# A change to a kernel

A Trainium2 kernel in raw Bass. Each change is traced through the code before it is run; then its result is given, and at the end why.

## The inputs

From the reference program:

~~~python
D_MODEL = 1024
BATCH = 1
SEQ = 512
DEPTH = 2
CTX_LEN = 256
GRID_W = 64
N_MOD = 6
RMS_EPS = 1e-6
NEG_INF = -1e30
D_POOL = D_MODEL // 2
POOL_WINDOWS = (2, 4, 8, 16)
D_POOL_GROUP = D_POOL // len(POOL_WINDOWS)
NA_HEAD_DIM = 64
D_NA = D_MODEL - D_POOL
NA_HEADS = D_NA // NA_HEAD_DIM
WIN_R = 8
WIN_C = 16
D_IN_EVEN = D_POOL + 3 * D_NA
RW_HEAD = 64
RW_HEADS = D_MODEL // RW_HEAD
DECAY_LORA = 64
AAA_LORA = 64
GATE_LORA = 128
GN_EPS = 64e-5
D_FF = 4 * D_MODEL
MEM_LEN = 256
HEAD_DIM = 64
N_CONV_GROUPS = 6
CONV_CH = N_CONV_GROUPS * HEAD_DIM
CONV_WIDTH = 31
N_Q_HEADS = 6
N_KV_HEADS = 2
SWA_Q = N_Q_HEADS * HEAD_DIM
SWA_KV = N_KV_HEADS * HEAD_DIM
WINDOW = 128
BLOCK = 128
N_MEM_HEADS = 4
MEM_W = N_MEM_HEADS * HEAD_DIM
D_MIX = CONV_CH + SWA_Q + MEM_W
D_IN = 2 * CONV_CH + SWA_Q + 2 * SWA_KV + MEM_W
D_FF_2 = 2816
ROPE_THETA = 10000.0
EPS = 1e-6
_drawn_inputs = setup_inputs
def setup_inputs(seed=0):
    out = dict(first_inputs(seed))
    for name, value in second_inputs(seed + 1).items():
        if name != "x":
            out[name + "_2"] = value
    return out
def setup_inputs(seed=0):
    import zlib
    import numpy as np
    out = dict(_drawn_inputs(seed))
    spreads = {}
    factors = {'ev_rpb': 8.0,
     'rw_w1': 8.0,
     'rw_w2': 8.0,
     'rw_a0': 3.79,
     'rw_a1': 4.809,
     'rw_a2': 4.802,
     'rw_kk': 3.08,
     'rw_lnb': 8.0,
     'ffn1_norm_2': 4.893,
     'mix_norm_2': 4.823,
     'conv_b_2': 2.883,
     'conv_ln_g_2': 4.988,
     'conv_ln_b_2': 5.543,
     'swa_q_norm_2': 8.0,
     'swa_k_norm_2': 8.0,
     'swa_sinks_2': 50.472,
     'mem_norm_2': 8.0,
     'mem_q_norm_2': 8.0,
     'mem_k_norm_2': 8.0,
     'ffn2_norm_2': 5.398}
    for name, (base, spread) in spreads.items():
        noise = np.random.default_rng([zlib.crc32(name.encode()), seed]).standard_normal(out[name].shape)
        drawn = base * np.exp(spread * noise) if base else spread * noise
        out[name] = jnp.asarray(drawn.astype(out[name].dtype))
    for name, factor in factors.items():
        out[name] = (out[name] * factor).astype(out[name].dtype)
    return out
~~~

## The kernel

This version passes the check below. Parts that the changes do not touch are left out, as marked.

~~~python
from collections import defaultdict
from contextlib import ExitStack
import numpy as np
import concourse.bass as bass
from concourse import mybir
P = 128
D = 1024
KD = D // P
LAT = 512
CTX = 256
TOK = LAT + CTX
FF1 = 4096
# ... lines 13 to 15 left out
C = 64
CHUNKS = TOK // C
CTX_CHUNKS = CTX // C
PAIRS = KD
NEG = -1e30
UNIT = KD * TOK
PANEL = KD * COLS
POOL_WINDOWS = (2, 4, 8, 16)
TAPS = 31
# ... lines 25 to 41 left out
def pack_panels(a):
# ... lines 43 to 76 left out
    heads = a["rw_wv"][0].reshape(D, PAIRS, 2, C)
# ... lines 78 to 84 left out
    for l in range(2):
# ... lines 86 to 88 left out
        conv, gate = w[:, 0:384].reshape(D, 3, P), w[:, 384:768].reshape(D, 3, P)
        q = w[:, 768:1152].reshape(D, 6, C)[:, Q_ORDER, :].reshape(D, 3, P)
        add(np.concatenate([q[:, 0], q[:, 1], q[:, 2], w[:, 1152:1280]], 1))
        add(np.concatenate([w[:, 1408:1664], conv[:, 0], gate[:, 0]], 1))
        add(np.concatenate([conv[:, 1], gate[:, 1], conv[:, 2], gate[:, 2]], 1))
# ... lines 94 to 200 left out
def build_program(nc, panels, vecs, consts, x_in, c_in, mem_in, pool_w, bias, pos, window_in, out, x_save):
    npanels = panels.shape[0]
    with ExitStack() as ctx:
# ... lines 204 to 206 left out
        def sem(name):
            if name not in sems:
                sems[name] = ctx.enter_context(nc.semaphore(name))
            return sems[name]
        arena = sb("arena", [P, 5 * UNIT + RING * PANEL])
# ... lines 212 to 214 left out
        square = sb("square", [P, 2, TOK])
# ... lines 216 to 222 left out
        ps = ctx.enter_context(nc.psum_tensor("ps", [P, 8, 512], F32))
# ... lines 224 to 257 left out
        sig = square[:, :, 0:LAT]
# ... lines 259 to 319 left out
        V = area(X0, CHUNKS, PAIRS, C)
        R = area(H0, KD, LAT)
        decay_in, a_in = area(H0 + KD * LAT, TOK), area(H0 + KD * LAT + TOK, TOK)
        gate_in = area(H0 + KD * LAT + 2 * TOK, LAT)
        LORA_SLOT = 3
        lora2 = area(RING0 + LORA_SLOT * PANEL, 3, D)
        k_sum = area(RING0 + LORA_SLOT * PANEL + 3 * D, LAT)
        y_pair = area(RING0 + LORA_SLOT * PANEL + 3 * D + LAT, LAT)
# ... lines 328 to 333 left out
        BLOCK = CHUNKS * C
        SET = 8 * BLOCK + 2 * LAT
# ... lines 336 to 348 left out
        v_turned = area(RING0 + SET + 2 * BLOCK + 4 * TOK, LAT)
        assert all(SET + 2 * BLOCK + 4 * TOK + LAT <= n for _, n in WORK)
        f_cs = square[:, 1, :]
        HALF = CHUNKS // 2
        E_HALF = float(np.exp(-0.5))
        JOBS = 2 * PAIRS
        GRAMS = CHUNKS // 2
        INVERSE = GRAMS + 2
        FEATURE_SLOTS = ((9, "norm"), (12, "decay"), (15, "rate"))
        ROOT_SLOT = 10
        EXPONENT_SLOT = 18
        KEY_SLOT = 21
        SLOTS = [(i, b) for i in range(INVERSE + 1 + 3 * (LEVELS - 1))
                 for b in range(2 if i == INVERSE - 1 or i > INVERSE else 1)]
        def last_level(d, h):
            first, second = C // 2 * d, C // 2 * (1 - d)
            of, to = slice(first, first + C // 2), slice(second, second + C // 2)
            return slice(C * h + of.start, C * h + of.stop), slice(C * h + to.start, C * h + to.stop), of, to
        def chunk_order(d):
            ctx_first = list(range(LAT // C, CHUNKS))
            lat = list(range(LAT // C))
            return ctx_first + lat if d == 0 else ctx_first[::-1] + lat[::-1]
        def two_banks(b, n=TOK):
            return ps[:, b:b + 2, :].rearrange("p a b -> p (a b)")[:, 0:n]
        def job_steps(e):
# ... lines 374 to 379 stand in the diff
                        e["prepare"](t - 1, slot, b)
                    if 0 <= t - 2 and slot > 2 and k < 3 * CHUNKS:
                        e[("state_in", "solve", "state_out")[k % 3]](t - 2, k // 3)
                        k += 1
                assert t < 2 or k == 3 * CHUNKS
                if t >= 3 and t % 2 == 1:
                    e["readout"]((t - 3) // 2)
        def model(e):
            e["load"]()
            e["norm_mod"](0, 0)
            e["mod"](0, 0, 4)
            e["gains"](0, 0)
            e["even_in"]()
            e["gains"](0, 1)
            e["attention"](even_units(), None)
            e["project"](2, SEG2, Y, Z, "attn")
            e["post"](Z, 0, 1)
            e["norm_mod"](0, 2)
            e["mlp"](SEG2, True)
            e["post"](Y, 0, 3)
            e["gains"](1, 0)
            e["gains"](1, 1)
            e["norm_mod"](1, 0)
# ... lines 403 to 408 stand in the diff
            e["mlp"](SEG1, False)
            e["post"](Y, 1, 3)
            for l in range(2):
                e["norm_vec"](0, LAT, "ffn1_norm", l, X)
                if l == 0:
                    e["tables"]()
                e["swiglu"]()
                e["half_step"]()
                e["norm_vec"](LAT, TOK, "mem_norm", l, X)
                e["norm_vec"](0, LAT, "mix_norm", l, X)
                e["mix_in"](l)
                e["attention"](conformer_units(l), l)
                e["conv"](l)
                e["project"](2, SEG1, Y, None, "attn")
                e["norm_vec"](0, LAT, "ffn2_norm", l, X)
                e["swiglu"]()
                e["half_step"]()
                e["norm_vec"](0, LAT, "final_norm", l, X)
            e["store"]()
        block = ctx.enter_context(nc.Block())
        def counting():
            n = defaultdict(int)
            def more(name, k=1):
                n[name] += k
                return n[name]
            def one(name):
                n[name] += 1
                return 1
            return n, more, one
        @block.sync
        def _(sp):
            n, more, one = counting()
            ends = []
            def load_panel(tiles, width=PANEL):
                p = len(ends)
                if p >= RING:
                    if ends[p - RING] > 0:
                        sp.wait_ge(sem("tile_done"), ends[p - RING])
                sp.dma_start(arena[:, RING0 + (p % RING) * PANEL:RING0 + (p % RING) * PANEL + width],
# ... lines 448 to 450 left out
            def load():
                sp.dma_start(raw_c[:, :, :], c_in).then_inc(sem("small_in"), 16)
                sp.dma_start(vec[:, :], vecs).then_inc(sem("small_in"), 16)
                sp.dma_start(X, x_in).then_inc(sem("x_in"), 16)
                load_panel(1)
                sp.dma_start(const[:, :], consts).then_inc(sem("const_in"), 16)
# ... lines 457 to 468 left out
            def project(count, segs, src, dest, ready):
                for _ in range(count):
                    load_panel(4 * len(segs))
            def mlp(segs, beside):
                for step, _ in enumerate(mlp_steps(len(FF1_GROUPS))):
                    if beside and step in MOD_STEPS:
                        mod(1, 2 * (step - MOD_STEPS[0]), 2 * (step - MOD_STEPS[0]) + 2)
                    for _ in range(2):
                        load_panel(4 * len(segs))
            def swiglu():
                for kind, g in mlp_steps(len(FF2_GROUPS)):
                    if kind == "up":
                        for _ in range(FF2_GROUPS[g] // 2):
                            load_panel(4)
                    else:
                        for _ in range(2):
                            load_panel(4, FF2_GROUPS[g] * COLS)
            def odd_in():
                load_panel(5)
                for _ in range(2):
                    load_panel(8)
                for _ in range(2):
                    load_panel(CHUNKS)
                load_panel(0, 3 * D)
# ... lines 493 to 499 stand in the diff
                    load_panel(tiles)
            def store():
                if 10 * KD > 0:
                    sp.wait_ge(sem("x_chunk"), 10 * KD)
                sp.dma_start(out, X[:, :, 0:LAT]).then_inc(sem("stored"), 16)
# ... lines 505 to 512 stand in the diff
        def _(pool):
            n, more, one = counting()
            def load():
                pool.dma_start(pool_wb, pool_w).then_inc(sem("pool_w"), 16)
                pool.memset(ones[:, :], 1.0).then_inc(sem("ones"), one("ones"))
            def conv_taps(l):
                n["tap_product"] += len(POOL_CHANNELS)
                for tap in range(1, TAPS):
                    for c in POOL_CHANNELS:
                        pool.wait_ge(sem("tap_product"), more("tap_product"))
                        if n["pool_tap"] - len(POOL_CHANNELS) + 1 > 0:
                            pool.wait_ge(sem("pool_tap"), n["pool_tap"] - len(POOL_CHANNELS) + 1)
                        pool.tensor_tensor(conv_y[:, c, :], conv_y[:, c, :], tap_product[c], ALU.add).then_inc(
                            sem("pool_tap"), one("pool_tap"))
            def attention(units, l):
                if l is not None:
                    conv_taps(l)
                heads = []
                for u, unit in enumerate(units):
                    h = unit["bias_head"]
# ... lines 533 to 545 left out
            def odd_in():
# ... lines 547 to 558 left out
            def prepare(j, i, b):
# ... lines 560 to 568 left out
                    pair = slice(2 * (i - 1), 2 * i)
                    mask_couplings(j, 0, sets[d]["xt"], pair)
                elif i == INVERSE:
                    if (LEVELS - 1) * j > 0:
                        pool.wait_ge(sem("first_product"), 2 * (LEVELS - 1) * j)
                    mask_couplings(j, 1, f_am, slice(0, CHUNKS))
                elif INVERSE < i <= INVERSE + 3 * (LEVELS - 3):
                    level, q = divmod(i - INVERSE - 1, 3)
                    if q == 1 and b == 0:
                        pool.wait_ge(sem("first_product"), 2 * ((LEVELS - 1) * j + level + 1))
                        mask_couplings(j, level + 2, f_am, slice(0, CHUNKS))
            def odd_out():
                if PAIRS > 0:
                    pool.wait_ge(sem("r_out"), PAIRS)
                pool.dma_start(X[:, :, 0:LAT], x_save).then_inc(sem("x_back"), 16)
                pool.dma_start(X[:, :, LAT:TOK], mem_in).then_inc(sem("mem_in"), 16)
            def tables():
                if 4 * KD > 0:
                    pool.wait_ge(sem("x_chunk"), 4 * KD)
                pool.dma_start(pos_i.bitcast(I32), pos).then_inc(sem("pos"), 16)
                pool.dma_start(window, window_in).then_inc(sem("pos"), 16)
# ... lines 590 to 596 stand in the diff
            n, more, one = counting()
            def panel():
                p = n["panel"]
                n["panel"] += 1
                pe.wait_ge(sem(f"panel{p % RING}"), 16 * (p // RING + 1))
                return ring[p % RING]
            def tile():
                if n["tile"] - 3 > 0:
                    pe.wait_ge(sem("tile_free"), n["tile"] - 3)
                n["tile"] += 1
                return ps[:, (n["tile"] - 1) % 4, :]
            def accumulate(dest, left, right, nk=KD, ready=None):
                for k in range(nk):
                    if ready:
                        pe.wait_ge(sem(ready), more(ready))
                    ins = pe.matmul(dest, left(k), right(k), start=(k == 0), stop=(k == nk - 1))
                ins.then_inc(sem("tile_done"), one("tile_done"))
            def columns(w, ms, src, segs, nk=KD, ready=None):
                for m in ms:
                    for a, b in segs:
                        accumulate(tile()[:, 0:b - a], lambda k: w[:, k, m * P:(m + 1) * P],
                                   lambda k: src[:, k, a:b], nk, ready)
                        ready = None
            def rows(w, lo, width, src, tok, cols, ready=None):
                for t in tok:
                    accumulate(tile()[:, 0:width], lambda k: src[:, k, t * P:(t + 1) * P],
                               lambda k: w[:, k, cols:cols + width], KD, ready)
                    ready = None
            def sums(lhs, count, lo, hi, src="square"):
# ... lines 626 to 628 left out
                for c in range(count):
                    if src == "square":
                        pe.wait_ge(sem("square"), more("square"))
                    for a, b, bank in norm_banks(lo, hi):
                        right = square[:, n["sq"] % 2, a - lo:b - lo] if src == "square" else conv_y[:, c, :]
                        ins = pe.matmul(ps[:, bank, 0:b - a], lhs, right, start=(c == 0), stop=(c == count - 1))
                    n["sq"] += src == "square"
# ... lines 636 to 640 left out
            def mod(i, lo, hi):
                for j in range(lo, hi, 2):
# ... lines 643 to 647 left out
                    for b in range(2):
                        pe.wait_ge(sem("tile_free"), done - 1 + b)
                        bank = tile()
                        for m in range(4):
                            ins = pe.transpose(bank[:, 2 * m:2 * m + 2], square[0:2, b, m * P:(m + 1) * P], ident[0:2, 0:2])
                        ins.then_inc(sem("tile_done"), one("tile_done"))
            def norm_mod(i, which):
                sums(ones[:, :], KD, 0, TOK if (i, which) != (1, 2) else LAT)
                n["source"] = "h_act"
            def norm_vec(lo, hi, name, l, src):
                sums(ones[:, :], KD, lo, hi)
                n["source"] = "h_dve"
            def post(src, i, which):
                sums(ones[:, :], KD, 0, TOK if i == 0 else LAT)
# ... lines 662 to 716 left out
            def project(count, segs, src, dest, ready):
# ... lines 718 to 722 left out
                for _ in range(count):
                    columns(panel(), range(4), src, segs)
            def mlp(segs, beside):
# ... lines 726 to 737 left out
            def swiglu():
# ... lines 739 to 751 left out
            def odd_in():
# ... lines 753 to 781 left out
            def features(j, i):
                p, d = divmod(j, 2)
                for at_slot, what in FEATURE_SLOTS:
                    if at_slot != i or (what == "norm" and d == 1):
                        continue
                    for bank, (a, b) in zip((4, 5), SEG2):
                        if n["feature_pe"] - 1 > 0:
                            pe.wait_ge(sem("feature_read"), n["feature_pe"] - 1)
                        if what == "norm":
                            pe.wait_ge(sem("key_square"), more("key_square"))
                            left, right = head_ones, square[:, 0, a:b]
# ... lines 793 to 798 left out
            def prepare(j, i, b):
# ... lines 800 to 875 left out
            def state_in(j, s):
# ... lines 877 to 885 left out
            def solve(j, s):
# ... lines 887 to 893 left out
                if c < LAT // C:
                    if n["y"] > 0:
                        pe.wait_ge(sem("y_read"), n["y"])
# ... lines 897 to 899 left out
            def state_out(j, s):
                d = j % 2
                S, c = sets[d], chunk_order(d)[s]
                pe.wait_ge(sem("update"), more("update"))
                if s < CHUNKS - 1:
                    for h in range(2):
                        ins = pe.matmul(ps[half(h), 6, 2 * C:3 * C], S["bkn"][:, c, half(h)], S["uv"][:, c, h, :],
                                        start=True, stop=True)
                    ins.then_inc(sem("to_state"), one("to_state"))
                if c < LAT // C:
                    for h in range(2):
                        ins = pe.matmul(ps[half(h), 7, 0:C], S["uv"][:, c, h, :], S["gram"][:, c, h, :],
                                        start=False, stop=True)
                    ins.then_inc(sem("y"), one("y"))
            def readout(p):
                pe.wait_ge(sem("read_dve"), more("read_dve"))
                n["read_dve"] += 2
                pe.matmul(ps[:, 0, :], head_ones, y_pair, start=True, stop=True).then_inc(sem("read_pe"), one("read_pe"))
                pe.matmul(ps[:, 1, :], head_ones, R[:, p, :], start=True, stop=True)
                for c in range(LAT // C):
                    for h in range(2):
                        pe.matmul(ps[half(h), 2, c * C:(c + 1) * C], V[half(1 - h), c, p, :],
                                  ccol("ident2", 0, C)[half(1 - h), :], start=True, stop=True)
# ... lines 923 to 929 stand in the diff
                for t in range(2):
                    accumulate(tile()[:, 0:CTX], lambda k: H[:, k, LAT + t * P:LAT + (t + 1) * P],
                               lambda k: w[:, k, CTX:2 * CTX])
                columns(panel(), range(4), H, SEG1, ready="h_dve")
                w = panel()
                columns(w, range(2), H, SEG1)
                for u in range(MIX_TILES):
                    if u < 6:
                        if u == 2:
                            w = panel()
                        columns(w, [(u + 2) % 4], H, SEG1)
                    else:
                        if u == 6:
                            w = panel()
                        rows(w, 0, P, H, [u - 6], 0)
                    if u < 8:
                        sums(head_ones, 1, 0, LAT if u < 6 else CTX)
                    if 1 <= u <= 4:
                        pe.wait_ge(sem("normed"), more("normed"))
                        if n["rotated"] > 0:
                            pe.wait_ge(sem("rotated_read"), n["rotated"])
                        pe.matmul(ps[:, 5, :], rotate, q2[:, u - 1, :], start=True, stop=True).then_inc(sem("rotated"), one("rotated"))
            def conv(l):
                pe.wait_ge(sem("tapped"), more("tapped"))
                sums(ones[:, :], 3, 0, LAT, "conv")
                sums(ones[:, :], 3, 0, LAT)
# ... lines 956 to 962 stand in the diff
            n, more, one = counting()
            sigmoid_used = [0, 0]
            def load():
                act.wait_ge(sem("small_in"), 32)
                act.activation(silu_c[:, :, :], raw_c[:, :, :], ACT.Sigmoid).then_inc(sem("sigmoid_c"), one("sigmoid_c"))
                n["source"] = "load"
            def squares(src, count, lo, hi, ready):
                if sigmoid_used[-1] > 0:
                    act.wait_ge(sem("tile_free"), sigmoid_used[-1])
                for c in range(count):
                    ready(c)
                    if n["sq"] - 1 + n["plain_sums"] > 0:
                        act.wait_ge(sem("summed"), n["sq"] - 1 + n["plain_sums"])
                    act.activation(square[:, n["sq"] % 2, 0:hi - lo], src(c), ACT.Square).then_inc(sem("square"), one("square"))
                    n["sq"] += 1
                act.wait_ge(sem("var"), more("var"))
                act.activation(rstd[:, 0:hi - lo], rstd[:, 0:hi - lo], ACT.Sqrt).then_inc(sem("std"), one("std"))
            def source():
                kind = n["source"]
                if kind == "load":
                    act.wait_ge(sem("x_in"), 16)
# ... lines 984 to 991 left out
            def norm_mod(i, which):
                hi = TOK if (i, which) != (1, 2) else LAT
                squares(lambda c: X[:, c, 0:hi], KD, 0, hi, source())
                act.wait_ge(sem("gains"), more("gains")) if which == 0 and i == 0 else None
                if (i, which) != (0, 0):
                    if 1 + 1 if i == 0 else 4 > 0:
                        act.wait_ge(sem("gains"), 1 + 1 if i == 0 else 4)
                for c in range(KD):
                    act.wait_ge(sem("scaled"), more("scaled"))
                    for v, (a, b) in enumerate(((0, LAT), (LAT, TOK))):
                        if b <= hi:
                            ins = act.activation(H[:, c, a:b], H[:, c, a:b], ACT.Identity,
                                                 bias=mod_col(i, 3 * (which // 2), v, c), scale=gain[:, i, which, v, c:c + 1])
# ... lines 1005 to 1007 left out
            def norm_vec(lo, hi, name, l, src):
# ... lines 1009 to 1019 left out
            def conv_tap(l, tap):
                for c in POOL_CHANNELS:
                    w, src = vcol(f"conv_w{l}", c * TAPS + tap), conv_in[:, c, tap:tap + LAT]
                    if tap == 0:
                        ins = act.activation(conv_y[:, c, :], src, ACT.Identity, bias=vcol(f"conv_b{l}", c), scale=w)
                    else:
                        if tap > 1:
                            act.wait_ge(sem("pool_tap"), more("pool_tap"))
                        ins = act.activation(tap_product[c], src, ACT.Identity, scale=w)
# ... lines 1029 to 1031 left out
            def attention(units, l):
                base = n["unit"]
                for i in range(len(units) + 2):
# ... lines 1035 to 1046 left out
                    if i >= 2:
# ... lines 1048 to 1052 left out
                        act.copy(probsT[:, u % 2, 0:w], turned_ps(w)).then_inc(sem("turned_copy"), one("turned_copy"))
                n["unit"] += len(units)
            def project(count, segs, src, dest, ready):
# ... lines 1056 to 1058 left out
            def post(src, i, which):
                hi = TOK if i == 0 else LAT
                nseg = n["last"]
                base = n["tile"] - KD * nseg
                squares(lambda c: src[:, c, 0:hi], KD, 0, hi, lambda c: act.wait_ge(sem("tile_free"), base + nseg * (c + 1)))
                n["x_chunk"] += KD
                n["source"] = "x_chunk"
            def mlp(segs, beside):
# ... lines 1067 to 1073 left out
                                    act.wait_ge(sem("tile_done"), n["tile"] + 1)
# ... lines 1075 to 1077 left out
            def swiglu():
# ... lines 1079 to 1086 left out
                            act.wait_ge(sem("tile_done"), n["tile"] + 1)
# ... lines 1088 to 1091 left out
            def half_step():
                n["x_chunk"] += KD
                n["source"] = "x_chunk"
            def odd_in():
# ... lines 1096 to 1101 left out
                act.activation(decay_in, square[:, 0, :], ACT.Tanh).then_inc(sem("lora"), one("lora"))
                act.copy(a_in, square[:, 1, :]).then_inc(sem("lora"), one("lora"))
# ... lines 1104 to 1108 left out
            def features(j, i):
                p, d = divmod(j, 2)
                for at_slot, what in FEATURE_SLOTS:
                    if at_slot != i or (what == "norm" and d == 1):
                        continue
                    if what == "norm":
                        act.wait_ge(sem("feature_dve"), more("feature_dve"))
                        for a, b in SEG2:
                            act.activation(square[:, 0, a:b], f_kk[:, a:b], ACT.Square).then_inc(
                                sem("key_square"), one("key_square"))
                        for bank, (a, b) in zip((4, 5), SEG2):
                            act.wait_ge(sem("feature_pe"), more("feature_pe"))
                            act.copy(rstd[:, a:b], ps[:, bank, 0:b - a]).then_inc(sem("feature_read"), one("feature_read"))
# ... lines 1122 to 1141 left out
            def prepare(j, i, b):
                p, d = divmod(j, 2)
                S = sets[d]
                if 1 <= i <= GRAMS:
# ... lines 1146 to 1148 left out
                    act.copy(S["bkn"][:, c:c + 2, :], bank[:, P:3 * P].rearrange("p (a b) -> p a b", a=2))
                    act.copy(f_x[:, c:c + 2, :], bank[:, 0:P].rearrange("p (a b) -> p a b", a=2)).then_inc(
# ... lines 1151 to 1154 left out
                        sem("values_read"), one("values_read"))
                elif i > INVERSE and (i - INVERSE - 1) % 3 == 0:
                    act.wait_ge(sem("first_product"), more("first_product"))
                    if i == INVERSE + 1 + 3 * (LEVELS - 2):
                        for h in range(2):
                            _, to_rows, _, _ = last_level(d, h)
                            ins = act.copy(f_y1[to_rows, b * HALF:(b + 1) * HALF, 0:C // 2],
                                           ps[to_rows, b, 0:HALF * C // 2].rearrange("p (c t) -> p c t", t=C // 2))
                        ins.then_inc(sem("first_copied"), one("first_copied"))
                        return
                    act.copy(f_y1[:, b * HALF:(b + 1) * HALF, :], chunked(ps[:, b, 0:HALF * C])).then_inc(
                        sem("first_copied"), one("first_copied"))
            def solve(j, s):
                d = j % 2
                S, c = sets[d], chunk_order(d)[s]
                act.wait_ge(sem("solved"), more("solved"))
                for h in range(2):
                    ins = act.copy(S["uv"][half(h), c, h, :], ps[half(h), 6, C:2 * C])
                ins.then_inc(sem("update"), one("update"))
            def readout(p):
                act.wait_ge(sem("read_pe"), more("read_pe", 2))
# ... lines 1176 to 1182 stand in the diff
                act.wait_ge(sem("angle"), more("angle"))
                act.activation(rope[:, 1, :], rope_tmp[:, 0, :], ACT.Sin).then_inc(sem("sine"), one("sine"))
                act.activation(rope[:, 0, :], rope_tmp[:, 0, :], ACT.Sin, scale=0.5).then_inc(sem("sine"), one("sine"))
            def mix_in(l):
                mem, heads = n["tile"], n["tile"] + 4
                gates = heads + 6
                for u in range(MIX_TILES):
                    if u in (1, 3, 5):
                        act.wait_ge(sem("tile_done"), gates + u + 1)
                        act.activation(conv_y[:, u // 2, :], ps[:, (gates + u) % 4, :], ACT.Sigmoid).then_inc(
                            sem("sigmoid"), one("sigmoid"))
                    if u < 8:
                        src = q2[:, u, :] if u < 6 else mk2[:, u - 6, :]
                        copied = heads + u + 1 if u < 6 else mem + u - 6 + 1
                        squares(lambda c: src, 1, 0, LAT if u < 6 else CTX, lambda c: act.wait_ge(sem("tile_free"), copied))
                n["tile"] += 4 + 12 + LAT // P
            def conv(l):
                act.wait_ge(sem("tapped"), more("tapped"))
                n["plain_sums"] += 3
                n["var"] += 1
                squares(lambda c: conv_y[:, c, :], 3, 0, LAT, lambda c: act.wait_ge(sem("centred"), more("centred")))
                for c in range(3):
                    act.wait_ge(sem("conv_z"), more("conv_z"))
                    act.activation(sig[:, c % 2, :] if c < 2 else rstd[:, 0:LAT], conv_y[:, c, :], ACT.Sigmoid).then_inc(sem("conv_sigmoid"), one("conv_sigmoid"))
# ... lines 1207 to 1213 stand in the diff
            n, more, one = counting()
            def settle(ins):
                ins.then_inc(sem("own"), one("own"))
                dve.wait_ge(sem("own"), n["own"])
            def tile():
                dve.wait_ge(sem("tile_done"), more("tile_done"))
                n["tile"] += 1
                return ps[:, (n["tile"] - 1) % 4, :]
            def load():
                dve.wait_ge(sem("small_in"), 32)
                settle(dve.tensor_scalar(omka[:, :], vcol("ka", 0, KD), -1.0, 1.0, ALU.mult, ALU.add))
                dve.wait_ge(sem("sigmoid_c"), more("sigmoid_c"))
                dve.tensor_tensor(silu_c[:, :, :], silu_c[:, :, :], raw_c[:, :, :], ALU.mult).then_inc(sem("silu"), one("silu"))
            def mod(i, lo, hi):
                for j in range(lo, hi):
                    if j % 2 == 0:
                        for r in range(2):
                            dve.tensor_copy(square[0:2, r, 0:COLS], tile()[0:2, :]).then_inc(
                                sem("tile_free"), one("tile_free"))
                    bank = tile()
                    b = vcol(f"ada_b{i}", 4 * j, 4)
# ... lines 1235 to 1237 left out
            def gains(i, part):
                if n["tile"] > 0:
                    dve.wait_ge(sem("tile_free"), n["tile"])
                for which in ((0,), (1, 2, 3))[part]:
                    for v in range(2):
                        g = vcol(f"norm_g{i}{which}", 0, KD)
                        chunk = (1, 2, 4, 5)[which]
                        m = mod_sb[:, i, v, chunk * KD:(chunk + 1) * KD]
                        ins = dve.scalar_tensor_tensor(gain[:, i, which, v, :], m, 0.0 if which % 2 else 1.0, g, ALU.add,
# ... lines 1247 to 1256 left out
            def norm_mod(i, which):
                hi = TOK if (i, which) != (1, 2) else LAT
# ... lines 1259 to 1262 left out
            def norm_vec(lo, hi, name, l, src):
# ... lines 1264 to 1273 left out
            def even_in():
# ... lines 1275 to 1279 left out
                for g, w in enumerate(POOL_WINDOWS):
# ... lines 1281 to 1283 left out
                    src, width = u, 1
                    while width < w:
                        dest = s0 if src is not s0 else s1
                        m = 792 - 2 * width + 1
                        settle(dve.tensor_tensor(dest[:, 0:m], src[:, 0:m], src[:, width:width + m], ALU.add))
                        src, width = dest, 2 * width
                    edge = ccol("pool_edge", 2 * (w // 2 - 1), w)
                    diff = Y[:, 4 + g, :]
                    for a, b, o in parts:
                        ins = dve.tensor_scalar(diff[:, a:b], src[:, o - w // 2:o - w // 2 + b - a], 1.0 / w, None, ALU.mult)
# ... lines 1294 to 1313 left out
            def conv_tap(l, tap):
                for c in DVE_CHANNELS:
                    w, src = vcol(f"conv_w{l}", c * TAPS + tap), conv_in[:, c, tap:tap + LAT]
                    if tap == 0:
                        ins = dve.tensor_scalar(conv_y[:, c, :], src, w, vcol(f"conv_b{l}", c), ALU.mult, ALU.add)
                    else:
                        dve.wait_ge(sem("tap"), n["tap"] - len(DVE_CHANNELS) + 1)
                        ins = dve.scalar_tensor_tensor(conv_y[:, c, :], src, w, conv_y[:, c, :], ALU.mult, ALU.add)
# ... lines 1322 to 1366 left out
            def project(count, segs, src, dest, ready):
# ... lines 1368 to 1375 left out
            def post(src, i, which):
                streams = ((0, LAT), (LAT, TOK)) if i == 0 else ((0, LAT),)
                hi = streams[-1][1]
                r = inverse_root(KD, 0, hi, 1.0 / D, 1e-6)
                if (i, which) == (1, 1):
                    dve.wait_ge(sem("x_back"), 16)
                for c in range(KD):
                    for v, (a, b) in enumerate(streams):
                        ins = dve.scalar_tensor_tensor(src[:, c, a:b], src[:, c, a:b], gain[:, i, which, v, c:c + 1],
                                                       r[:, a:b], ALU.mult, ALU.mult)
                    ins.then_inc(sem("gated"), one("gated"))
                for c in range(KD):
                    dve.wait_ge(sem("gated"), n["gated"] - KD + c + 1)
                    dve.tensor_tensor(X[:, c, 0:hi], X[:, c, 0:hi], src[:, c, 0:hi], ALU.add).then_inc(sem("x_chunk"), one("x_chunk"))
# ... lines 1390 to 1395 left out
            def mlp(segs, beside):
# ... lines 1397 to 1408 left out
            def swiglu():
                for kind, g in mlp_steps(len(FF2_GROUPS)):
                    for c in range(8 if kind == "down" else FF2_GROUPS[g]):
                        if kind == "up":
# ... lines 1413 to 1417 left out
                            gate = tile()
                            dve.wait_ge(sem("tile_free"), n["tile_free"])
                            dve.tensor_tensor(hid, gate, hid, ALU.mult).then_inc(sem("tile_free"), one("tile_free"))
                        else:
                            add_up(c, 0, LAT, g == 0)
            def half_step():
# ... lines 1424 to 1427 left out
            def odd_in():
# ... lines 1429 to 1445 left out
                raw(square[:, 0, :], SEG2)
                mix(5, K, LAT)
                raw(square[:, 1, :], SEG2)
# ... lines 1449 to 1459 left out
                copies(R, range(8), SEG1)
# ... lines 1461 to 1467 left out
            def features(j, i):
# ... lines 1469 to 1509 left out
            def prepare(j, i, b):
# ... lines 1511 to 1515 left out
                if i == 0:
# ... lines 1517 to 1521 left out
                    dve.tensor_tensor(S["kr"][:, 0:lat, 1, :], chunked(R[:, p, :]), inc[:, 0:lat, :], ALU.mult)
# ... lines 1523 to 1525 left out
                    if d == 1:
                        settle(dve.scalar_tensor_tensor(R[:, p, :], k_sum, vcol("rk", p), R[:, p, :], ALU.mult, ALU.mult))
# ... lines 1528 to 1569 left out
            def state_in(j, s):
# ... lines 1571 to 1576 left out
                dve.wait_ge(sem("from_state"), more("from_state"))
                dve.scalar_tensor_tensor(w0_neg[:, d, :], ps[:, 6, 0:C], -1.0, S["bv"][:, c, :], ALU.mult,
                                             ALU.add).then_inc(sem("residual"), one("residual"))
            def state_out(j, s):
                d = j % 2
                S, c = sets[d], chunk_order(d)[s]
                if s < CHUNKS - 1:
                    dve.wait_ge(sem("to_state"), more("to_state"))
                    dve.wait_ge(sem("residual"), n["residual"])
                    dve.scalar_tensor_tensor(state[:, d, :], ps[:, 6, 2 * C:3 * C], chunk_decay[:, d, c:c + 1],
                                                 state_dec[:, d, :], ALU.mult, ALU.add).then_inc(sem("state"), one("state"))
                if c < LAT // C:
                    dve.wait_ge(sem("y"), more("y"))
                    y, raw = y_pair[:, c * C:(c + 1) * C], ps[:, 7, 0:C]
                    if d == 0:
                        dve.tensor_copy(y, raw).then_inc(sem("y_read"), one("y_read"))
                    else:
                        dve.wait_ge(sem("y_read"), n["y_read"])
                        dve.tensor_tensor(y, y, raw, ALU.add).then_inc(sem("y_read"), one("y_read"))
            def readout(p):
                dve.wait_ge(sem("y_read"), n["y_read"])
# ... lines 1598 to 1612 stand in the diff
                two_pi = 2 * np.pi
                first = 6.28125
                second = float(np.float32(np.round((two_pi - first) * 2 ** 19) / 2 ** 19))
                third = two_pi - first - second
                magic = 1.5 * 2 ** 23
                settle(dve.tensor_copy(ang, pos_i.bitcast(I32)))
                settle(dve.tensor_scalar(ang, ang, ccol("inv_freq"), None, ALU.mult))
                settle(dve.tensor_scalar(turns, ang, 1.0 / two_pi, magic, ALU.mult, ALU.add))
                settle(dve.tensor_scalar(turns, turns, magic, None, ALU.subtract))
                for part in (first, second, third):
                    settle(dve.scalar_tensor_tensor(ang, turns, -part, ang, ALU.mult, ALU.add))
                dve.tensor_scalar(ang, ang, 3.1415925, -3.1415925, ALU.min, ALU.max).then_inc(sem("angle"), one("angle"))
                dve.wait_ge(sem("sine"), more("sine", 2))
                cos = rope[:, 0, :]
                settle(dve.tensor_tensor(cos, cos, cos, ALU.mult))
                settle(dve.tensor_scalar(cos, cos, -2.0, 1.0, ALU.mult, ALU.add))
            def mix_in(l):
                settle(dve.memset(conv_in[:, :, 0:TAPS - 1], 0.0))
                for c in range(2):
                    dve.tensor_copy(mk2[:, c, :], tile()[:, 0:CTX]).then_inc(sem("tile_free"), one("tile_free"))
                for t in range(2):
# ... lines 1634 to 1637 left out
                for u in range(MIX_TILES):
# ... lines 1639 to 1643 left out
                    else:
                        gate = tile()
# ... lines 1646 to 1665 left out
                dve.tensor_copy(stat[:, 15:16], q2[:, 0, 0:1]).then_inc(sem("roped"), one("roped"))
            def conv(l):
                dve.wait_ge(sem("tap"), n["tap"])
                dve.wait_ge(sem("pool_tap"), more("pool_tap", (TAPS - 1) * len(POOL_CHANNELS)))
                dve.tensor_copy(stat[:, 15:16], conv_y[:, 0, 0:1]).then_inc(sem("tapped"), one("tapped"))
                dve.wait_ge(sem("summed"), more("summed", 3))
                for c in range(3):
                    dve.scalar_tensor_tensor(conv_y[:, c, :], ps[:, 4, :], -1.0 / 384, conv_y[:, c, :], ALU.mult, ALU.add).then_inc(sem("centred"), one("centred"))
                dve.wait_ge(sem("centred"), n["centred"])
                dve.tensor_copy(stat[:, 14:15], conv_y[:, 0, 0:1]).then_inc(sem("var"), one("var"))
                r = inverse_root(3, 0, LAT, 1.0 / 384, 1e-6)
                for c in range(3):
                    settle(dve.scalar_tensor_tensor(conv_y[:, c, :], conv_y[:, c, :], vcol(f"conv_ln_g{l}", c), r, ALU.mult,
                                                    ALU.mult))
                for c in range(3):
                    dve.tensor_scalar(conv_y[:, c, :], conv_y[:, c, :], vcol(f"conv_ln_b{l}", c), None, ALU.add).then_inc(sem("conv_z"), one("conv_z"))
                for c in range(3):
                    dve.wait_ge(sem("conv_sigmoid"), more("conv_sigmoid"))
                    s = sig[:, c, :] if c < 2 else rstd[:, 0:LAT]
                    ins = dve.tensor_tensor(Y[:, c, 0:LAT], conv_y[:, c, :], s, ALU.mult)
                ins.then_inc(sem("convolved"), one("convolved"))
# ... lines 1687 to 1693 stand in the diff
    import concourse.bacc as _bacc
    from concourse import mybir as _mybir
    from concourse.bass_utils import run_bass_kernel_spmd as _run
    a = {k: _np.asarray(v) for k, v in inputs.items()}
    def features(x):
        return x.reshape(-1, KD, P).transpose(2, 1, 0)
    arrays = dict(
        panels=pack_panels(a), vecs=pack_vectors(a), consts=pack_constants(),
        x_in=features(_np.concatenate([a["x"][0], a["ctx"][0]], 0)),
        c_in=features(_np.stack([a["c"][0], a["c_ctx"]], 0)),
        mem_in=features(a["mem_2"][0]),
        pool_w=a["ev_pool_w"][0].transpose(1, 0, 2),
        bias=pack_bias(a["ev_rpb"][0]),
        pos=_np.repeat(a["positions_2"].astype(_np.int32).reshape(1, LAT), P, 0),
        window=pack_window(),
    )
    arrays = {f"in_{k}": _np.ascontiguousarray(v) for k, v in arrays.items()}
    nc = _bacc.Bacc("TRN2", target_bir_lowering=False, num_devices=1)
    args = [nc.dram_tensor(k, v.shape, _mybir.dt.from_np(v.dtype), kind="ExternalInput").ap() for k, v in arrays.items()]
    out = nc.dram_tensor("out_x", (P, KD, LAT), F32, kind="ExternalOutput").ap()
    x_save = nc.dram_tensor("x_save", (P, KD, LAT), F32, kind="Internal").ap()
# ... lines 1715 to 1717 left out
~~~

## The check

Each version is built for the chip and then run in the instruction-level simulator with its race detector on. The run must end, and the outputs must be finite and agree with the reference within bounds. A version can fail by a data race, a semaphore race, a deadlock, NaN or inf, wrong values, a read of memory that it has not written, or a refusal by the build. The simulator fills memory that was never written with NaN and refuses most reads of bytes that still belong to an earlier tile.

## Change 1, to the kernel above

~~~diff
--- before.py
+++ after.py
@@ -374,6 +374,8 @@
             for t in range(JOBS + 2):
                 k = 0
                 for slot, b in SLOTS:
+                    if t >= 4 and t % 2 == 0 and slot == 2:
+                        e["readout_end"]((t - 4) // 2)
                     if t < JOBS and b == 0:
                         e["features"](t, slot)
                     if 0 <= t - 1 < JOBS:
@@ -403,6 +405,7 @@
             e["odd_in"]()
             job_steps(e)
             e["odd_out"]()
+            e["readout_end"](PAIRS - 1)
             e["project"](2, SEG1, R, Z, "odd")
             e["post"](Z, 1, 1)
             e["norm_mod"](1, 2)
@@ -493,7 +496,9 @@
                 for _ in range(2):
                     load_panel(4)
             def odd_out():
-                if PAIRS > 0:
+                sp.wait_ge(sem("y_read"), JOBS * (LAT // C))
+            def post(src, i, which):
+                if (i, which) == (1, 1):
                     sp.wait_ge(sem("r_out"), PAIRS)
             def mix_in(l):
                 for tiles in (4, 4, 4, 4, LAT // P):
@@ -505,8 +510,8 @@
                 sp.wait_ge(sem("stored"), 16)
             skip = lambda *a: None
             model(dict(load=load, mod=mod, gains=skip, norm_mod=skip, even_in=even_in, attention=skip, project=project,
-                       post=skip, mlp=mlp, odd_in=odd_in, features=skip, prepare=skip, state_in=skip, solve=skip, state_out=skip,
-                       readout=skip, odd_out=odd_out, tables=skip, norm_vec=skip, swiglu=swiglu, half_step=skip,
+                       post=post, mlp=mlp, odd_in=odd_in, features=skip, prepare=skip, state_in=skip, solve=skip, state_out=skip,
+                       readout=skip, readout_end=skip, odd_out=odd_out, tables=skip, norm_vec=skip, swiglu=swiglu, half_step=skip,
                        mix_in=mix_in, conv=skip, store=store))
             assert len(ends) == npanels
         @block.gpsimd
@@ -590,7 +595,7 @@
             skip = lambda *a: None
             model(dict(load=load, mod=mod, gains=skip, norm_mod=skip, even_in=even_in, attention=attention, project=skip,
                        post=skip, mlp=skip, odd_in=odd_in, features=skip, prepare=prepare, state_in=skip, solve=skip, state_out=skip,
-                       readout=skip, odd_out=odd_out, tables=tables, norm_vec=skip, swiglu=skip, half_step=skip,
+                       readout=skip, readout_end=skip, odd_out=odd_out, tables=tables, norm_vec=skip, swiglu=skip, half_step=skip,
                        mix_in=skip, conv=skip, store=skip))
         @block.tensor
         def _(pe):
@@ -923,7 +928,9 @@
                 pe.matmul(ps[:, 3, :], lora2[:, 2, p * P:(p + 1) * P], gate_in, start=True, stop=True).then_inc(sem("read_pe"), one("read_pe"))
                 pe.wait_ge(sem("read_act"), more("read_act"))
                 pe.matmul(ps[:, 4, :], head_ones, square[:, 0, 0:LAT], start=True, stop=True).then_inc(sem("read_pe"), one("read_pe"))
-                pe.wait_ge(sem("r_out"), more("r_out"))
+                pe.wait_ge(sem("read_dve"), n["read_dve"])
+                pe.wait_ge(sem("bonus"), more("bonus"))
+                pe.wait_ge(sem("gate"), more("gate"))
             def mix_in(l):
                 w = panel()
                 columns(w, range(2), H, SEGM, ready="h_dve")
@@ -956,7 +963,7 @@
             skip = lambda *a: None
             model(dict(load=load, mod=mod, gains=skip, norm_mod=norm_mod, even_in=even_in, attention=attention,
                        project=project, post=post, mlp=mlp, odd_in=odd_in, features=features, prepare=prepare, state_in=state_in,
-                       solve=solve, state_out=state_out, readout=readout, odd_out=skip, tables=skip,
+                       solve=solve, state_out=state_out, readout=readout, readout_end=skip, odd_out=skip, tables=skip,
                        norm_vec=norm_vec, swiglu=swiglu, half_step=skip, mix_in=mix_in, conv=conv, store=skip))
         @block.scalar
         def _(act):
@@ -1176,7 +1183,8 @@
                 act.copy(v_turned, ps[:, 2, :]).then_inc(sem("read_act_v"), one("read_act_v"))
                 act.wait_ge(sem("read_dve"), more("read_dve", 2))
                 act.activation(square[:, 0, 0:LAT], y_pair, ACT.Square).then_inc(sem("read_act"), one("read_act"))
-                n["read_pe"] += 1
+                act.wait_ge(sem("read_pe"), more("read_pe"))
+                act.copy(square[:, 0, 0:LAT], ps[:, 3, :]).then_inc(sem("gate"), one("gate"))
                 act.wait_ge(sem("read_dve"), more("read_dve"))
                 act.activation(rstd[:, 0:LAT], rstd[:, 0:LAT], ACT.Sqrt).then_inc(sem("read_act_root"), one("read_act_root"))
             def tables():
@@ -1207,7 +1215,7 @@
             skip = lambda *a: None
             model(dict(load=load, mod=mod, gains=skip, norm_mod=norm_mod, even_in=even_in, attention=attention,
                        project=project, post=post, mlp=mlp, odd_in=odd_in, features=features, prepare=prepare, state_in=skip, solve=solve,
-                       state_out=skip, readout=readout, odd_out=skip, tables=tables, norm_vec=norm_vec, swiglu=swiglu,
+                       state_out=skip, readout=readout, readout_end=skip, odd_out=skip, tables=tables, norm_vec=norm_vec, swiglu=swiglu,
                        half_step=half_step, mix_in=mix_in, conv=conv, store=skip))
         @block.vector
         def _(dve):
@@ -1598,15 +1606,19 @@
                 dve.tensor_copy(stat[:, 15:16], y_pair[:, 0:1]).then_inc(sem("read_dve"), one("read_dve"))
                 dve.wait_ge(sem("read_pe"), more("read_pe"))
                 dve.scalar_tensor_tensor(y_pair, ps[:, 0, :], -1.0 / C, y_pair, ALU.mult, ALU.add).then_inc(sem("read_dve"), one("read_dve"))
-                dve.wait_ge(sem("read_pe"), more("read_pe", 2))
+                n["read_pe"] += 1
+                dve.wait_ge(sem("read_act_v"), more("read_act_v"))
+                dve.tensor_tensor(v_turned, v_turned, ps[:, 1, :], ALU.mult).then_inc(sem("bonus"), one("bonus"))
+                dve.wait_ge(sem("read_pe"), more("read_pe"))
                 dve.tensor_scalar(rstd[:, 0:LAT], ps[:, 4, :], 1.0 / C, 64e-5, ALU.mult, ALU.add).then_inc(sem("read_dve"), one("read_dve"))
-                dve.wait_ge(sem("read_act_v"), more("read_act_v"))
-                settle(dve.tensor_tensor(v_turned, v_turned, ps[:, 1, :], ALU.mult))
+            def readout_end(p):
                 dve.wait_ge(sem("read_act_root"), more("read_act_root"))
                 settle(dve.reciprocal(rstd[:, 0:LAT], rstd[:, 0:LAT]))
                 settle(dve.scalar_tensor_tensor(y_pair, y_pair, vcol("lng", p), rstd[:, 0:LAT], ALU.mult, ALU.mult))
+                dve.wait_ge(sem("bonus"), n["bonus"])
                 settle(dve.scalar_tensor_tensor(y_pair, y_pair, vcol("lnb", p), v_turned, ALU.add, ALU.add))
-                dve.tensor_tensor(R[:, p, :], y_pair, ps[:, 3, :], ALU.mult).then_inc(sem("r_out"), one("r_out"))
+                dve.wait_ge(sem("gate"), more("gate"))
+                dve.tensor_tensor(R[:, p, :], y_pair, square[:, 0, 0:LAT], ALU.mult).then_inc(sem("r_out"), one("r_out"))
             def tables():
                 dve.wait_ge(sem("pos"), 32)
                 ang, turns = rope_tmp[:, 0, :], rope_tmp[:, 1, :]
@@ -1687,7 +1699,7 @@
             skip = lambda *a: None
             model(dict(load=load, mod=mod, gains=gains, norm_mod=norm_mod, even_in=even_in, attention=attention,
                        project=project, post=post, mlp=mlp, odd_in=odd_in, features=features, prepare=prepare, state_in=state_in, solve=skip,
-                       state_out=state_out, readout=readout, odd_out=skip, tables=tables, norm_vec=norm_vec,
+                       state_out=state_out, readout=readout, readout_end=readout_end, odd_out=skip, tables=tables, norm_vec=norm_vec,
                        swiglu=swiglu, half_step=half_step, mix_in=mix_in, conv=conv, store=skip))
 def kernel(**inputs):
     import numpy as _np
~~~

### Trace

1. Hunks in order.
 - `job_steps`: `readout_end((t - 4) // 2)` at slot 2 of even t >= 4.
 - `model`: `readout_end(PAIRS - 1)` after `odd_out`.
 - SP: the `odd_out` wait becomes `y_read >= JOBS * (LAT // C)`; a new `post` waits `r_out >= PAIRS` at (1, 1). SP's model dict gets `post` and `readout_end=skip`.
 - Pool, PE and ACT dicts: `readout_end=skip`.
 - PE `readout`: the closing `r_out` wait becomes waits on `read_dve`, `bonus` and `gate`.
 - ACT `readout`: waits a third `read_pe`, copies bank 3 into `square[:, 0, 0:LAT]`, increments `gate`.
 - DVE `readout`: the bonus product (bank 1, `v_turned`) moves ahead of the bank 4 read and increments `bonus`. The tail becomes `readout_end`, which reads the gate from `square`.

2. Trips. JOBS = 16, so t runs 0 to 17. `readout` runs at t = 3, 5, ..., 17 for p = 0..7. `readout_end` runs at t = 4, ..., 16 for p = 0..6, and p = 7 after `odd_out`. GRAMS = 6 and INVERSE = 8, so slot 2 appears once, with b = 0. Each p ends exactly once, before the next `readout`.

3. Counts in one readout. PE increments `read_pe` at banks 0, 3 and 4: three. ACT takes 2 and then 1. DVE takes 1, skips 1, takes 1. DVE increments `read_dve` at the stat copy, the centring and the bank 4 read: three. PE takes 1 and adds 2, so its closing wait is 3p + 3; ACT takes 2 and then 1. `bonus` and `gate` rise by one per p, and `n["bonus"]` is p + 1 in `readout_end(p)`. All agree.

4. Does the ACT gate copy overwrite squares that PE still reads? Bank 4's matmul reads `square[:, 0, 0:LAT]` and increments `read_pe` to 3p + 3. ACT waits for that value before `act.copy(square[:, 0, 0:LAT], ps[:, 3, :])`. Closed. The bank 3 matmul was issued earlier and matmuls complete in program order (the Trainium skill, "TensorE: Matmul & The Clock Gate"), so the gate value is present.

5. Is bank 1 complete when DVE forms the bonus earlier? DVE waits `read_act_v`. ACT increments it after waiting `read_pe` 3p + 2, an increment on the bank 3 matmul, issued after those of banks 1 and 2. The chain holds. The product has one PSUM input and one SBUF input, which is legal for VectorE.

6. Can PE reuse banks 0 to 4 too early, now that `r_out` is no longer waited for? Bank 0 is read before `read_dve` 3p + 2; bank 4 gives 3p + 3; bank 1 gives `bonus`; bank 3 gives `gate`; bank 2 is read before `read_act_v`, which precedes `bonus`. PE waits for all of these. `readout_end` touches no PSUM. The Trainium skill's PSUM page makes two engines in one bank and quadrant an error; here each reuse follows the reader's completion.

7. What survives from `readout(p)` to `readout_end(p)`? `rstd`, `square[:, 0]`, `y_pair`, `v_turned`. In the gap lie features at slots 0 and 1 and prepare at slots 0 and 1. The printed feature slots are 9, 12 and 15, so ACT's key squares and `rstd` copies come at slot 9. ACT waits `feature_dve` there; DVE's increment line is not printed. `f_cs` is `square[:, 1, :]`, another half. `y_pair` is written by `state_out` only when slot > 2, later on DVE's queue. At t = 4 that is job 2, d = 0, a fresh copy. R at prepare slot 0 is pair (t - 2) // 2, against (t - 4) // 2 for the end: 1 against 0 at t = 4.

8. Do reads in `readout_end` follow their writers? `read_act_root` is ACT's last increment and follows ACT's wait on `read_dve` 3p + 3, so it covers `rstd` and the centred `y_pair`. `bonus` covers `v_turned`, `gate` covers `square`. The in-place steps use `settle`. The next write of `v_turned`, by ACT in `readout(p + 1)`, waits on `read_pe`, which follows DVE's stat copy, issued after the settled read.

9. Can the relaxed SP wait let panels overwrite live data? `y_read` gets 8 increments in each of 16 jobs: 128, the exact value waited for, and the last chunk of job 15 is a latent one. BLOCK is 768, SET is 7168; `v_turned` starts 7168 + 1536 + 3072 = 11776 floats after RING0 and ends at 12288. With COLS = 512 a panel is 4096 floats, so this is the tail of ring slot 2. `lora2`, `k_sum` and `y_pair` fill slot 3: 3072 + 512 + 512 = 4096.

10. The line of RING is left out. The arena is 30720 + 4096 * RING floats. Four slots give 188416 bytes; five give 204800, and `square` alone adds 6144, leaving about 2 KiB of 208 KiB, less than `rstd` needs. RING is therefore four. The lora panel goes to slot 3, so the two project panels go to slots 0 and 1, holding job tables that the last `y_read` shows to be consumed. They spare `v_turned`, `y_pair` and `lora2`. The next panels, slots 2 and 3, belong to `mlp` and come after SP's `post` waits `r_out` 8. Closed.

11. Is there a cycle? PE's new waits need only ACT and DVE work of `readout`. Pool's `odd_out` waits `r_out` 8 before writing X; DVE skips `odd_out` and runs `readout_end(7)`, which does not wait for Pool. SP's `post` waits for the same end. No cycle.

12. Does PE's project read R before `R[:, 7, :]` is written? PE formerly waited `r_out` in every `readout`; that wait is gone. The printed `columns(panel(), range(4), src, segs)` passes no `ready`, and panel arrival follows `y_read`, not `r_out`. The call does pass `"odd"` as its `ready` argument, and the lines at the head of PE's `project`, where such a wait would stand, are left out. This cannot be settled from print; an unprinted gap is no shown race.

13. The DVE project line reuses Z only after PE's tiles; ACT's later `square` writes in `post` wait on `tile_free`, which DVE increments after `readout_end(7)`.

14. Weighing: every printed new access has an ordering line. The riskiest closed access is the project panel load beside the last readout, closed by the `y_read` wait and the slots. The remaining danger is the unprinted wait for `"odd"` on PE, whose absence would be a data race on R. The forecast is a pass, with that reserve.

Verdict before the run: it passes the check (chance of passing: 70 in 100).

### Result

The version failed with a data race.

~~~text
RaceCondition: Single-core race (core 0)
WRITE(arena) without proper synchronization with prior op READ(arena) which is PE instruction #11293, but this WRITE is only synchronized with PE instructions through #11292. The current op is SDMA packets on HWDGE queue of SP (qSPDynamicHW) engines 0,1,2,3,4,5,6,7,8,9,10,11,12,13,14,15 (#59 on engine 0).
Prior Instruction I-15027 :  PE Matmult wait:S[read_dve]>=22 out=[dt.float32@ps_set:[[4096, 128], [1, 512]]] in=[dt.float32@arena_set+46592:[[47104, 128], [1, 512]], dt.float32@const_set+128:[[1503, 128], [1, 128]]] start_tensor_calc=True stop_tensor_calc=True tile_size=(128, 128) tile_position=(0, 0)  update:S[read_pe]++1
Current Instruction I-164 :  SP DMACopy wait:S[tile_done]>=275 out=[dt.float32@arena_set+43008:[[47104, 128], [1, 4096]]] in=[dt.float32@in_panels_set+28835840:[[4096, 128], [1, 4096]]] queue=qSPDynamicHW mode=Copy oob_is_err=True cce_op=AluOpType.bypass single_packet=False ant_dge_precooked=True  update:S[panel3]+=16
~~~

## Trying a fix

SP's panel write at arena 43008 = 30720 + 3 * 4096 fills slot 3; the PE read at 46592 is `y_pair` (43008 + 3072 + 512), the bank 0 matmul of `readout(7)`, waiting `read_dve` 22 = 3 * 7 + 1. Step 10 misplaced the panels: after the lora panel in slot 3, SP's `odd_in` loads two more, into slots 0 and 1. The project panels therefore take slots 2 and 3, over `v_turned`, `lora2` and `y_pair`. The changed `odd_out` wait, `y_read` 128, precedes that readout's PE work; the wait in `post` comes after these loads. A repair must hold both loads until `readout_end(7)` has used `v_turned` and `y_pair`. `r_out` 8 marks this. Waiting in `odd_out` covers both slots and, through panel arrival, PE's reads of `R`.

~~~diff
--- before.py
+++ after.py
@@ -497,5 +497,5 @@
                     load_panel(4)
             def odd_out():
-                sp.wait_ge(sem("y_read"), JOBS * (LAT // C))
+                sp.wait_ge(sem("r_out"), PAIRS)
             def post(src, i, which):
                 if (i, which) == (1, 1):
~~~

`r_out` 8 follows DVE's last read of `y_pair` and, through `gate` and `bonus`, all PE and ACT work of the last readout, so neither project panel can meet live data. `readout_end(7)` needs no new panel, so no cycle arises; the wait in `post` becomes redundant. The deferred tails stay. The remaining risk is a second fault in left-out lines, such as a `rstd` or `square` writer in slots 0 to 2; the printed slots show none. Chance of passing: 85 in 100.

The patched version passed the check.

The pass confirms the `r_out` wait in `odd_out`; the patched version was not run on a chip. It cures the fault: both project panels now follow the last uses of `v_turned`, `lora2` and `y_pair`. Given up is SP's early project load beside the last readout; the deferred `readout_end` work stays. The wait in `post` is now redundant and could go. One detail of the try is corrected: ACT's final `Sqrt` of the last readout comes after `gate`, and `r_out` 8 follows it through `read_act_root`, not through `gate` or `bonus`.

## Why change 1 failed

A panel of the ring may be loaded only after the last earlier use of every buffer whose bytes it fills. The ring's own wait does not give that here: it watches only `tile_done`, which nothing in `readout` increments, and the lora panel adds 0 tiles, so it protects nothing that `readout` keeps in the ring. Before the change, `odd_out` held both project panels until `r_out` reached `PAIRS`.

A chip would be harmed too: by the code, weights could replace `y_pair` and `lora2` during `readout(7)`. By the Trainium skill's page "DMA: Bandwidth & Descriptors" the DMA engines themselves wait on no semaphore, so a wait on SP before the issue has to hold the transfer back.

The trace in hindsight. Step 10 went wrong at "The lora panel goes to slot 3, so the two project panels go to slots 0 and 1". It took lora for the last panel of `odd_in`, although the diff's context just above `def odd_out()` prints `for _ in range(2): load_panel(4)`. Those eight tiles match DVE's `copies(R, range(8), SEG1)`. The claims that follow in step 10 fall with it: the project panels do not spare `v_turned`, `y_pair` and `lora2`, and the `mlp` panels begin at slot 0.

Step 9 had already placed `v_turned` in slot 2 and `lora2`, `k_sum` and `y_pair` in slot 3. The slot 2 overlap with `v_turned` was likely a race too; the message does not name it. Step 8, in naming ACT in `readout(p + 1)` as the next writer of `v_turned`, is wrong for p = 7: no `readout(8)` follows, and the next writer is that panel.

Step 12's concern about `R` has no force in the patched version: PE's `panel()` there waits for data loaded after `r_out` reached 8. Step 14's claims that every printed new access had an ordering line, and that the `y_read` wait and the slots closed the project panel load, fall with step 10.

To carry over. When a wait that guards a panel ring is weakened or moved, list every `load_panel` call in queue order, including those printed only as diff context, and check that each load the wait held back still follows the last earlier use of the buffers whose bytes it fills.
